# A change to a kernel

A Trainium2 kernel in Tile. Each change is traced through the code before it is run; then its result is given, and at the end why.

## The inputs

From the reference program:

~~~python
D_MODEL = 1024
BATCH = 1
SEQ = 1024
DEPTH = 1
DEC_BATCH = 8
DEC_SEQ = 1
PAST_LEN = 512
PAGE_SIZE = 128
D_MIX = D_MODEL
HEAD_DIM = 64
D_NSA = D_MIX // 2
N_HEADS = D_NSA // HEAD_DIM
N_KV = 2
GROUP = N_HEADS // N_KV
D_KV = 2 * N_KV * HEAD_DIM
CMP_BLOCK = 64
N_SELECT = 16
WINDOW = 512
Q_BLOCK = 64
D_POOL = D_MIX // 4
POOL_WINDOWS = (2, 4, 8, 16)
N_POOL_GROUPS = 4
POOL_GROUP_DIM = D_POOL // N_POOL_GROUPS
POOL_MAX = 16
D_GMLP = D_MIX - D_NSA - D_POOL
N_GMLP_GROUPS = 4
GMLP_GROUP_DIM = D_GMLP // N_GMLP_GROUPS
CHUNK = 128
D_IN = 2 * D_NSA + 3 * D_KV + 3 * N_HEADS + 2 * D_POOL + 3 * D_GMLP
EPS = 1e-6
NEG_INF = -1e30
SEL_FORCED = 1e4
SEL_INVALID = -1e4
kernel_name = 'hymba_nsa_pool_gmlp_step'
_first_inputs = setup_inputs
_narrow_inputs = setup_inputs
~~~

The reference program's inputs, by name, type and shape:

~~~text
x_prompt: float32 [1, 1024, 1024]
x_sample: float32 [8, 1, 1024]
cache_kv_cmp: float32 [1, 40, 128, 2, 2, 64]
cache_kv_sel: float32 [1, 40, 128, 2, 2, 64]
cache_kv_win: float32 [1, 8, 512, 2, 2, 64]
state_pool: float32 [1, 8, 15, 256]
page_table: int32 [8, 4]
norm_pre: float32 [1, 1024]
w_in: float32 [1, 1024, 3096]
cmp_pe: float32 [1, 2, 64, 64]
cmp_w1: float32 [1, 2, 64, 64]
cmp_w2: float32 [1, 2, 64, 64]
pool_w: float32 [1, 4, 64, 64]
pool_scale: float32 [1, 256]
gmlp_norm: float32 [1, 256]
gmlp_ws: float32 [1, 4, 128, 128]
gmlp_bs: float32 [1, 4, 128]
w_out: float32 [1, 1024, 1024]
norm_post: float32 [1, 1024]
~~~

## The kernel

This version passes the check below. Parts that the changes do not touch are left out, as marked.

~~~python
from contextlib import ExitStack
from inspect import isgeneratorfunction
import numpy as np
import concourse.bass as bass
import concourse.tile as tile
from concourse import mybir
from concourse._compat import with_exitstack
F32 = mybir.dt.float32
F16 = mybir.dt.float16
I32 = mybir.dt.int32
AF = mybir.ActivationFunctionType
ALU = mybir.AluOpType
AX = mybir.AxisListType
NT = 1032
CH = 344
# ... lines 16 to 18 left out
(G_KSK, G_KWK, G_KSV, G_KWV, G_Q, G_KCK, G_KCV, G_ZC0, G_U0, G_ZC1, G_U1,
 G_PIN0, G_ZB0, G_PIN1, G_ZB1, G_V0, G_ZA) = (0, 1, 2, 3, 4, 8, 9, 10, 11, 12, 13, 14, 15, 16, 17, 18, 19)
CP = {}
CT = {}
CE = {}
CD = {}
def _lay(table, items):
    o = 0
    for name, n in items:
        table[name] = (o, n)
        o += n
    return o
NCT = _lay(CT, [("ts", 1024), ("tw", 640)])
NCP = _lay(CP, [("tc", 128), ("mc", 128), ("sl", 8), ("bm", 8),
                ("cnt", 32), ("qsc", 4)])
# ... lines 34 to 40 stand in the diff
    nc = tc.nc
    V, S, G, Y = nc.vector, nc.scalar, nc.gpsimd, nc.sync
    PS = bass.MemoryType.PSUM
    fp = ctx.enter_context(tc.tile_pool(name="fp", bufs=2, space=PS))
    sp = ctx.enter_context(tc.tile_pool(name="sp", bufs=2, space=PS))
    op = ctx.enter_context(tc.tile_pool(name="op", bufs=2, space=PS))
    C = tc.alloc_tile_pool(name="C", bufs=1, side="left")
    W = tc.alloc_tile_pool(name="W", bufs=1, side="left")
    X = tc.alloc_tile_pool(name="X", bufs=1, side="left")
    RW = tc.alloc_tile_pool(name="RW", bufs=1, side="right")
    D = tc.alloc_tile_pool(name="D", bufs=1, side="right")
    ctx.enter_context(tc.manual_schedule())
    def mm(out, l, r, st, en):
        nc.tensor.matmul(out, lhsT=l, rhs=r, start=st, stop=en)
# ... lines 55 to 83 left out
    live = [0]
    now = [0.0]
    pool = [0.0]
    def later(us):
        pool[0] = max(pool[0], now[0]) + us
        return pool[0]
    def until(t):
        while now[0] < t:
            yield
# ... lines 93 to 119 left out
    cpt = C.tile([128, NCP], F32, name="cpt")
    ctt = C.tile([128, NCT], F32, name="ctt")
    cdt = C.tile([128, NCD], F32, name="cdt")
    bstt = C.tile([128, 256], F32, name="bstt")
    gnb = D.tile([128, 256], F32, name="gnb")
# ... lines 125 to 127 left out
    kl = [C.tile([128, NT], F16, name=f"kl{b}") for b in range(2)]
    vn = [C.tile([128, 18, 128], F16, name=f"vn{b}") for b in range(2)]
    mxg = C.tile([128, 2, 2, NT], F16, name="mxg")
    vnh = C.tile([128, 2, 8, 256], F16, tag="mxp", name="vnh")
# ... lines 132 to 144 left out
    one1 = C.tile([128, 128], F32, name="one1")
    oda = C.tile([128, 64], F32, name="oda")
    psc2 = C.tile([128, 2], F32, name="psc2")
    R = X.tile([128, NT], F32, name="R")
    xh = [X.tile([128, NT], F16, name=f"xh{k}") for k in range(8)]
    xl = [X.tile([128, NT], F16, name=f"xl{k}") for k in range(8)]
    cet = D.tile([128, NCE], F32, name="cet")
    ssq = D.tile([128, 8], F32, name="ssq")
    nhalf32 = D.tile([128, 32], F32, name="nhalf32")
    pett = D.tile([128, 128], F32, name="pett")
# ... lines 155 to 159 left out
    ptt = D.tile([1, 32], I32, name="ptt")
    knw = [D.tile([128, 2, 8], F16, name=f"knw{b}") for b in range(2)]
    igd = D.tile([128, 2], F32, name="igd")
    def ccp(name):
        o, n = CP[name]
        return cpt[:, o:o + n]
    def ccd(name):
        o, n = CD[name]
        return cdt[:, o:o + n]
    def cce(name):
        o, n = CE[name]
        return cet[:, o:o + n]
    def t32(name, shape=None, dt=F32):
        return W.tile(shape or [128, NT], dt, tag="t32", name=name, bufs=5)
    pet = pett.rearrange("p (r c) -> p r c", r=2)
    bst = bstt.rearrange("p (f i) -> p f i", f=2)
    w1b = [swl[:, :, 0:128], swl[:, :, 128:256]]
    w2k = swl[:, :, 256:512]
    w2v = swl[:, :, 512:576]
# ... lines 179 to 191 stand in the diff
    def split_w(gi):
        raw = raws.pop(gi)
        if gi == "vg":
            ws = D.tile([128, 2, 8, 152], F16, tag="vs", name="wsvg", bufs=1)
            parts = ((raw[0], 0, 128), (raw[1], 128, 152))
# ... lines 197 to 202 stand in the diff
                later(3.8)
                G.tensor_scalar(r, r, 64.0, None, ALU.mult)
                G.tensor_tensor(ws[:, 1, :, a:b], r, ws[:, 0, :, a:b], ALU.subtract)
            else:
                V.scalar_tensor_tensor(ws[:, 1, :, a:b], r, 64.0, ws[:, 0, :, a:b], ALU.mult, ALU.subtract)
        wsp[gi] = ws
    def hilo(hi, lo, src):
        S.activation(hi, src, AF.Copy)
        V.tensor_tensor(lo, src, hi, ALU.subtract)
    xraw = {}
    def load_x(k):
        xraw[k] = t32(f"xr{k}")
        Y.dma_start(xraw[k], A["xT"][k])
    def split_x(k):
        x = xraw[k]
        g = ccd("gpre")[:, k:k + 1]
        S.activation(xh[k], x, AF.Copy, scale=g)
        V.scalar_tensor_tensor(xl[k], x, g, xh[k], ALU.mult, ALU.subtract)
    def sq_x(k):
# ... lines 222 to 230 stand in the diff
        if n not in pgv:
            pgv[n] = Y.value_load(ptt[0:1, n:n + 1], min_val=0, max_val=39)
        return bass.ds(pgv[n], 1)
    draw = {}
    def load_cmp(b):
        t = D.tile([128, 2, 512], F32, tag="draw", name=f"cr{b}", bufs=2)
        for j in range(4):
            Y.dma_start(t[:, :, j * 128:(j + 1) * 128],
                        A["ccmp"][page(b, j)].rearrange("o p (r c) -> (o p) r c", r=2))
        draw["c", b] = t
    def load_kv(kv, b):
        t = D.tile([128, 2, 512], F32, tag="draw", name=f"{kv}r{b}", bufs=2)
        for j in range(4):
            Y.dma_start(t[:, 0, j * 128:(j + 1) * 128],
                        A["csel" + kv][page(b, j)].rearrange("o p c -> (o p) c"))
        Y.dma_start(t[:, 1], A["cwin" + kv][b])
        draw[kv, b] = t
    dloads = [("c", b) for b in range(8)] + [("k", b) for b in range(8)] + [("v", b) for b in range(8)]
    def nxt_load():
        if dloads:
            kind, b = dloads.pop(0)
            if kind == "c":
                load_cmp(b)
            else:
                load_kv(kind, b)
    def dhl(name):
        return D.tile([128, 2, 1024], F16, tag="dhl", name=name, bufs=2)
    def small_w():
        for o, n, dst in ((0, 832, swl), (832, 256, wpl)):
            r = D.tile([128, n], F32, tag="draw", name=f"swr{o}", bufs=2)
            Y.dma_start(r, A["sw"][:, o:o + n])
            S.activation(dst[:, 0], r, AF.Copy, scale=64.0)
            V.scalar_tensor_tensor(dst[:, 1], r, 64.0, dst[:, 0], ALU.mult, ALU.subtract)
        r2 = D.tile([128, 4, 128], F32, tag="draw", name="swr2", bufs=2)
        Y.dma_start(r2, A["sw"][:, 1088:1600].rearrange("p (g i) -> p g i", g=4))
        V.tensor_tensor(r2, r2, cce("tril").unsqueeze(1).to_broadcast([128, 4, 128]), ALU.mult)
        r2f = r2.rearrange("p g i -> p (g i)")
        S.activation(wst[:, 0], r2f, AF.Copy, scale=64.0)
        V.scalar_tensor_tensor(wst[:, 1], r2f, 64.0, wst[:, 0], ALU.mult, ALU.subtract)
# ... lines 270 to 285 stand in the diff
        c0 = c * CH
        mm(ps, ws[:, 0, k], xh[k][:, c0:c0 + CH], st, False)
        mm(ps, ws[:, 0, k], xl[k][:, c0:c0 + CH], False, False)
# ... lines 289 to 325 stand in the diff
    ssd = D.tile([8, 1], F32, name="ssd")
    rsd = D.tile([8, 1], F32, name="rsd")
    V.tensor_scalar(ssq, pq[:, 0:8], 1.0 / 1024, EPS, ALU.mult, ALU.add)
# ... lines 329 to 346 stand in the diff
    V.tensor_scalar(psc2, ccd("psc"), 1.0 / 128, None, ALU.mult)
    def evac(t, ps, c, scale):
        c0 = c * CH
        V.scalar_tensor_tensor(t[:, c0:c0 + CH], ps, scale, R[:, c0:c0 + CH], ALU.mult, ALU.mult)
    def post_k(b, t):
        G.dma_start(A[("o_ks", "o_kw")[b]][0], t)
        kh = t32(f"kh{b}", [128, NT], F16)
        S.activation(kh, t, AF.Copy)
        V.tensor_tensor(kl[b], t, kh, ALU.subtract)
        for d in range(2):
            for k in range(2):
                G.dma_start(ka[b][d * 64:d * 64 + 64, k], kh[k * 64:k * 64 + 64, 0:1024])
        V.tensor_copy(knw[b][:, 0], kh[:, 1024:NT])
        V.tensor_copy(knw[b][:, 1], kl[b][:, 1024:NT])
    def post_v(b, t):
        G.dma_start(A[("o_ks", "o_kw")[b]][1], t)
        vh = D.tile([128, 2, 1152], F16, tag="vs", name=f"vh{b}", bufs=1)
        G.memset(vh[:, :, NT:1152], 0.0)
        hilo(vh[:, 0, :NT], vh[:, 1, :NT], t)
        Y.dma_start_transpose(out=vn[b], in_=vh.rearrange("p a c -> p (a c)"))
    def post_q(g, t):
        tv = t[:, 0:1024].rearrange("p (i c) -> p i c", c=128)
        for k in range(2):
            a = k * 64
            S.activation(qa[a:a + 64, :, 2 * g + k], tv[a:a + 64], AF.Copy)
        V.tensor_copy(qd32[:, g], t[:, 1024:NT])
        for k in range(2):
            a, b = k * 64, 64 - k * 64
            V.tensor_tensor(qa[b:b + 64, :, 2 * g + k], tv[a:a + 64], qa[a:a + 64, :, 2 * g + k], ALU.subtract)
    for gg, b in ((g0, 0), (g1, 1)):
# ... lines 377 to 380 left out
    order = [G_KSV, G_KWV, G_V0, "vg", G_Q, G_Q + 1, G_Q + 2, G_Q + 3, G_KCK, G_KCV,
             G_ZA, G_ZA + 1, G_ZA + 2, G_ZA + 3,
# ... lines 383 to 385 left out
    def prefetch(gi):
        if gi in nxt:
            split_w(nxt[gi])
        if gi in nx2:
            load_w(nx2[gi])
    def tgroup(gi, scale, post, pre=None):
# ... lines 392 to 394 left out
        prefetch(gi)
        ws = wsp[gi]
        t = t32(f"t{gi}")
        for c in range(3):
            if c == 0 and pre is not None:
                evac(t, pre, c, scale)
                continue
            ps = fp.tile([128, 512], F32, tag="f", name=f"ps{gi}_{c}")[:, :CH]
            for k in range(8):
                t_mms(ps, ws, c, k, k == 0, k == 7)
            def done(c=c, ps=ps):
                evac(t, ps, c, scale)
# ... lines 407 to 409 left out
    def compress(jobs, nm, fin):
        ps = sp.tile([128, 1024], F32, tag="s", name=f"cps{nm}")
        for q, (r, hl, c0, dst) in enumerate(jobs):
            o = ps[:, q * 512:q * 512 + 512]
            mm(o, w1b[r][:, 0], hl[:, 0, c0:c0 + 512], True, False)
            mm(o, w1b[r][:, 0], hl[:, 1, c0:c0 + 512], False, False)
            mm(o, w1b[r][:, 1], hl[:, 0, c0:c0 + 512], False, True)
        def done():
            th = D.tile([128, 1024], F32, tag="th", name=f"th{nm}", bufs=1)
            S.activation(th, ps, AF.Tanh, scale=1.0 / 128)
            V.scalar_tensor_tensor(th, th, 1.0, ps, ALU.add, ALU.mult)
            for q, (r, hl, c0, dst) in enumerate(jobs):
                V.tensor_reduce(dst, th[:, q * 512:q * 512 + 512].rearrange("p (n c) -> p n c", c=64), AX.X, ALU.add)
            hold[fin] = 1
        return 1.3, done
    chl = {}
    def add_pe(b):
        x = draw["c", b]
        for r in range(2):
            xv = x[:, r].rearrange("p (n c) -> p n c", c=64)
            G.tensor_tensor(xv, xv, pet[:, r].unsqueeze(1).to_broadcast([128, 8, 64]), ALU.add)
# ... lines 431 to 437 stand in the diff
        add_pe(0)
        add_pe(1)
        prep("c", 0)
        yield 0, None
        for b in range(8):
            if b < 6:
                add_pe(b + 2)
            if b < 7:
                prep("c", b + 1)
            hl = chl.pop(("c", b))
            yield compress([(r, hl, r * 512, ms[:, r, b * 8:b * 8 + 8]) for r in range(2)], f"d{b}", f"cd{b}")
    kchl = {}
    def post_kc(r, t):
        G.dma_start(A["o_kc"][r], t)
        x = t32(f"xk{r}", [128, 1024])
        V.tensor_tensor(x.rearrange("p (n c) -> p n c", c=64), t[:, 0:1024].rearrange("p (n c) -> p n c", c=64),
                        pet[:, r].unsqueeze(1).to_broadcast([128, 16, 64]), ALU.add)
        hl = t32(f"kch{r}", [128, 2, 1024], F16)
        hilo(hl[:, 0], hl[:, 1], x)
        kchl[r] = hl
    def prompt_cmp():
        for r in range(2):
            yield compress([(r, kchl[r], h * 512, mp[:, r, h * 8:h * 8 + 8]) for h in range(2)], f"p{r}", f"cp{r}")
        need("cp0", "cp1")
        mph = D.tile([128, 2, 2, 16], F16, name="mph")
        for r in range(2):
            S.activation(mph[:, r, 0], mp[:, r], AF.Copy, scale=2.0 ** -7)
            V.scalar_tensor_tensor(mph[:, r, 1], mp[:, r], 2.0 ** -7, mph[:, r, 0], ALU.mult, ALU.subtract)
        mv = D.tile([128, 2, 4, 2, 16], F16, name="mv")
        V.memset(mv, 0.0)
        for k in range(2):
            for h in range(2):
                V.tensor_copy(mv[k * 64:k * 64 + 64, h, :, k],
                              mph[k * 64:k * 64 + 64, 1, h].unsqueeze(1).to_broadcast([64, 4, 16]))
# ... lines 472 to 484 left out
        def done():
            kf = kca.rearrange("p h k n -> p h (k n)")
            S.activation(kf[:, 0], ps[:, 0:32], AF.Copy, scale=2.0 ** -12)
            V.memset(kf[:, 1], 0.0)
            for k in range(2):
                r, c = slice(k * 64, k * 64 + 64), slice(k * 16, k * 16 + 16)
                V.scalar_tensor_tensor(kf[r, 1, c], ps[r, c], 2.0 ** -12, kf[r, 0, c], ALU.mult, ALU.subtract)
            vc = D.tile([128, 64], F32, name="vc")
            S.activation(vc, o2, AF.Copy, scale=2.0 ** -12)
            vb = t32("vb", [128, 8, 64])
            V.tensor_tensor(vb, vc.unsqueeze(1).to_broadcast([128, 8, 64]),
                            ccp("bm").unsqueeze(2).to_broadcast([128, 8, 64]), ALU.mult)
            hilo(vbd[:, 0], vbd[:, 1], vb.rearrange("p s d -> p (s d)"))
            hold["kvc"] = 1
        yield 0.35, done
    def cmp_attn(bt):
        yield from wait("kvc", "invg")
# ... lines 502 to 511 left out
        def done():
# ... lines 513 to 517 left out
            m = W.tile([128, 32], F32, tag="cm", name=f"cm{bt}", bufs=1)
            m3 = m.rearrange("p (i s) -> p i s", s=8)
            mb = m.unsqueeze(2).to_broadcast([128, 32, 16])
            V.tensor_tensor(t, ps.rearrange("p (i s n) -> p i s n", s=8, n=16),
                            tab.unsqueeze(2).to_broadcast(B4), ALU.add)
            yield
            V.tensor_reduce(m, tf, AX.X, ALU.max)
            V.tensor_tensor(tf, tf, mb, ALU.subtract)
            tq = t.rearrange("p i s n -> p i (s n)")
            V.tensor_tensor(t, t, ccp("sl").unsqueeze(1).unsqueeze(3).to_broadcast(B4), ALU.mult)
            S.activation(tq, tq, AF.Exp)
            yield
            V.tensor_tensor(t, t, mk.unsqueeze(2).to_broadcast(B4), ALU.mult)
# ... lines 531 to 535 left out
            hl = t32(f"chl{bt}", [128, 2, 512], F16)
            tt = t.rearrange("p i s n -> p (i s n)")
            S.activation(hl[:, 0], tt, AF.Copy)
            yield
            V.tensor_tensor(hl[:, 1], tt, hl[:, 0], ALU.subtract)
            Y.dma_start_transpose(out=pct[:, bt * 8:bt * 8 + 8], in_=hl.rearrange("p h c -> p (h c)"))
            hold[f"pct{bt}"] = 1
            grab(-2)
        yield 1.7, done
    def dec_q():
        V.memset(qd, 0.0)
        for k in range(2):
            a = k * 64
            src = qd32[a:a + 64].rearrange("p g b -> p b g")
            V.tensor_copy(qd[a:a + 64, 0, :, k * 4:k * 4 + 4], src)
            V.tensor_tensor(qd[a:a + 64, 1, :, k * 4:k * 4 + 4], src, qd[a:a + 64, 0, :, k * 4:k * 4 + 4],
                            ALU.subtract)
    qdf = [qd[:, h].rearrange("p b h -> p (b h)") for h in range(2)]
    def dec_gates():
# ... lines 555 to 562 stand in the diff
        for k in range(8):
            mm(ps[0:64, 0:24], xdr[:, 0, k], ws[:, 0, k, 128:152], k == 0, False)
            mm(ps[0:64, 0:24], xdr[:, 1, k], ws[:, 0, k, 128:152], False, False)
            mm(ps[0:64, 0:24], xdr[:, 0, k], ws[:, 1, k, 128:152], False, k == 7)
        def done():
            gt = D.tile([64, 8, 3], F32, name="gt")
            gs = D.tile([64, 3], F32, name="gs")
            rr = D.tile([64, 8], F32, name="rr")
            rc = D.tile([64, 1], F32, name="rc")
            V.tensor_tensor(rr, R[0:64, 1024:NT], cce("oneh")[0:64], ALU.mult)
            V.tensor_reduce(rc, rr, AX.X, ALU.add)
            V.tensor_scalar(rc, rc, -1.0 / 64, None, ALU.mult)
            V.tensor_tensor(gt, ps[0:64, 0:24].rearrange("p (s j) -> p s j", j=3),
                            cce("gsel")[0:64].rearrange("p (s j) -> p s j", j=3), ALU.mult)
            V.tensor_reduce(gs, gt.rearrange("p s j -> p j s"), AX.X, ALU.add)
            S.activation(gs, gs, AF.Exp, scale=rc)
# ... lines 579 to 584 left out
    def dec_k():
        st = sp.tile([128, 2, 8, 4, 16], F32, tag="s", name="st")
        for b in range(8):
# ... lines 588 to 591 left out
            hl = chl.pop(("k", b))
            for br in range(2):
                for j in range(4):
                    c0 = br * 512 + j * 128
                    mm(st[:, br, b, j], hl[:, 0, c0:c0 + 128], qd[:, :, b], True, False)
                    mm(st[:, br, b, j, 0:8], hl[:, 1, c0:c0 + 128], qd[:, 0, b], False, True)
            def done(b=b):
                both = D.tile([128, 2, 4, 16, 8], F32, tag="th", name="stl", bufs=1)
                lo, sts = both[:, 0], both[:, 1]
                for br in range(2):
                    lb = lo[:, :, br * 8:br * 8 + 8].rearrange("p j b h -> p b j h")
                    S.activation(lb, st[:, br, :, :, 8:16], AF.Copy)
# ... lines 604 to 607 left out
    def dec_soft():
        prep("v", 0)
        mdh = D.tile([128, 2, 2, 64], F16, name="mdh")
        for r in range(2):
            S.activation(mdh[:, r, 0], ms[:, r], AF.Copy, scale=2.0 ** -7)
            V.scalar_tensor_tensor(mdh[:, r, 1], ms[:, r], 2.0 ** -7, mdh[:, r, 0], ALU.mult, ALU.subtract)
        mdd = D.tile([128, 2, 2, 64], F16, name="mdd")
        for h in range(2):
            V.tensor_copy(mdd[:, h], mdh[:, 1, h].unsqueeze(1).to_broadcast([128, 2, 64]))
# ... lines 617 to 629 left out
        def done_a():
            S.activation(kcd[:, 0], ps[:, 0:64], AF.Copy, scale=2.0 ** -12)
            V.scalar_tensor_tensor(kcd[:, 1], ps[:, 0:64], 2.0 ** -12, kcd[:, 0], ALU.mult, ALU.subtract)
            S.activation(vcd[:, 0], ps[:, 64:192], AF.Copy, scale=2.0 ** -12)
            V.scalar_tensor_tensor(vcd[:, 1], ps[:, 64:192], 2.0 ** -12, vcd[:, 0], ALU.mult, ALU.subtract)
# ... lines 635 to 638 left out
        s2 = sp.tile([128, 1024], F32, tag="s", name="s2")
        for br in range(2):
            o = s2[br * 64:br * 64 + 64, 512:520]
# ... lines 642 to 644 left out
        for j in range(4):
            nc.tensor.transpose(s2[:, j * 128:j * 128 + 128], sts[:, j].rearrange("p b h -> p (b h)"), cce("ident"))
        def done_b():
            pd = D.tile([128, 640], F32, tag="th", name="pd", bufs=1)
            V.tensor_tensor_reduce(pd[:, 0:520], s2[:, 0:520], cce("td"), cce("nsl"), 3e38, ALU.add, ALU.min,
                                   sm[:, 0:1])
            S.activation(pd[:, 0:520], pd[:, 0:520], AF.Exp, bias=sm[:, 0:1], scale=-1.0, accum_out=sm[:, 1:2])
# ... lines 652 to 656 left out
            S.activation(ph[:, 0, 0:520], pd[:, 0:520], AF.Copy, scale=sm[:, 1:2])
            yield
            V.scalar_tensor_tensor(ph[:, 1, 0:520], pd[:, 0:520], sm[:, 1:2], ph[:, 0, 0:520],
                                   ALU.mult, ALU.subtract)
            ptd = D.tile([128, 10, 128], F16, name="ptd")
            Y.dma_start_transpose(out=ptd, in_=ph.rearrange("p h c -> p (h c)"))
# ... lines 663 to 669 left out
        def done_c():
# ... lines 671 to 673 left out
            S.activation(pc, pc, AF.Exp, bias=sm[0:64, 2:3], scale=-1.0, accum_out=sm[0:64, 3:4])
# ... lines 675 to 678 left out
            S.activation(pch[:, 0], pc, AF.Copy, scale=sm[0:64, 3:4])
            V.scalar_tensor_tensor(pch[:, 1], pc, sm[0:64, 3:4], pch[:, 0], ALU.mult, ALU.subtract)
            pcd = D.tile([128, 1, 64], F16, name="pcd")
            Y.dma_start_transpose(out=pcd, in_=pch.rearrange("p h c -> p (h c)"))
            hold["pcd"] = pcd
        yield 0.15, done_c
    def dec_v():
# ... lines 686 to 688 left out
        for b in range(8):
            if b < 7:
                prep("v", b + 1)
            hl = chl.pop(("v", b))
            if b == 0:
# ... lines 694 to 697 left out
                p2 = pcd[:, 0]
                mm(od[:, 0], vcd[:, 0], p2, False, False)
                mm(od[:, 0], vcd[0:64, 1], p2[0:64], False, False)
            for br in range(2):
                for j in range(4):
# ... lines 703 to 705 left out
                    mm(od[:, :, b * 8:b * 8 + 8], hl[:, 0, c0:c0 + 128], ptd[:, j:j + 6:5, q0:q0 + 8], False, False)
                    mm(od[:, 0, b * 8:b * 8 + 8], hl[:, 1, c0:c0 + 128], ptd[:, j, q0:q0 + 8], False, en)
            def done():
                t = D.tile([128, 64], F32, name="odt")
                S.activation(t, od[:, 1], AF.Copy)
                V.tensor_tensor(oda, od[:, 0], t, ALU.add)
            yield 0.45, (done if b == 7 else None)
    def n_mms(ps, ws, i, c0, n):
        for k in range(8):
            a, l = xh[k][:, i * 128:i * 128 + 128], xl[k][:, i * 128:i * 128 + 128]
            mm(ps, a, ws[:, 0, k, c0:c0 + n], k == 0, False)
            mm(ps, l, ws[:, 0, k, c0:c0 + n], False, False)
            mm(ps, a, ws[:, 1, k, c0:c0 + n], False, k == 7)
    def d_mms(ps, ws, c0):
        for k in range(8):
            w0, w1 = ws[:, 0, k, c0:c0 + 128], ws[:, 1, k, c0:c0 + 128]
            mm(ps, w0, xh[k][:, 1024:NT], k == 0, False)
            mm(ps, w0, xl[k][:, 1024:NT], False, False)
            mm(ps, w1, xh[k][:, 1024:NT], False, k == 7)
    yza_t = {}
    def vgroup():
        big = C.tile([128, 2, 8, 256], F32, tag="yza", name="vbig")
        yza_t["v"] = big
        v32 = big[:, 0]
        ws = wsp[G_V0]
        for h in range(2):
            ps = fp.tile([128, 4, 128], F32, tag="f", name=f"v0ps{h}")
            for t4 in range(4):
                n_mms(ps[:, t4], ws, h * 4 + t4, 0, 128)
            def done_0(h=h, ps=ps):
                S.activation(v32[:, h * 4:h * 4 + 4, 0:128], ps, AF.Copy, scale=1.0 / 64)
            yield 5.4, done_0
            prefetch((G_V0, "vg")[h])
        wg = wsp["vg"]
        ps = fp.tile([128, 512], F32, tag="f", name="vdps")
        d_mms(ps[:, 0:8], ws, 0)
        d_mms(ps[:, 8:16], wg, 0)
        def done_d(ps=ps):
            V.scalar_tensor_tensor(vnd, ps[:, 0:16].rearrange("p (f b) -> p f b", f=2), 1.0 / 64,
                                   R[:, 1024:NT].unsqueeze(1).to_broadcast([128, 2, 8]), ALU.mult, ALU.mult)
# ... lines 746 to 754 left out
        def done_s(ps=ps):
            vf = vnd.rearrange("p f b -> p (f b)")
            V.tensor_scalar(sqd, ps[:, 0:16], 1.0 / 64, EPS, ALU.mult, ALU.add)
            G.tensor_tensor(sqd, sqd, nhalf32[:, 0:16], ALU.pow)
# ... lines 759 to 763 left out
            G.dma_start(A["o_gvs"], vnd)
        yield 0.1, done_s
        for i0, n in ((0, 3), (3, 3), (6, 2)):
# ... lines 767 to 770 left out
            def done_1(i0=i0, n=n, pv=pv):
                S.activation(v32[:, i0:i0 + n, 128:256], pv[:, :, 0:128], AF.Copy, scale=1.0 / 64)
                for t in range(n):
                    S.activation(invg[:, i0 + t].rearrange("p s j -> p (s j)"), pv[:, t, 128:152], AF.Exp,
                                 scale=rsn[:, i0 + t:i0 + t + 1])
                if i0 == 6:
                    V.tensor_scalar(invg, invg, 1.0, 2.0 ** -10, ALU.add, ALU.mult)
                    hold["invg"] = 1
                    return vnorm()
            yield 1.6 * n, done_1
    def vnorm():
        big = yza_t.pop("v")
        v32, sq = big[:, 0], big[:, 1]
        S.activation(sq, v32, AF.Square)
        yield
        ss = D.tile([128, 8, 4], F32, name="vss")
        V.tensor_reduce(ss, sq.rearrange("p t (g c) -> p (t g) c", c=64), AX.X, ALU.add)
        r2 = D.tile([128, 8], F32, name="vr2")
        V.tensor_tensor(r2, rst, rst, ALU.mult)
        V.tensor_tensor(ss, ss, r2.unsqueeze(2).to_broadcast([128, 8, 4]), ALU.mult)
# ... lines 791 to 807 stand in the diff
        if c == 0:
            need("vn")
            yza_t["z"] = C.tile([128, 8, 512], F32, tag="yza", name="yza")
        yza = yza_t["z"]
        ws = wsp[G_ZA + c]
        def half(h):
            ps = fp.tile([128, 4, 128], F32, tag="f", name=f"zps{c}{h}")
            for t4 in range(4):
                n_mms(ps[:, t4], ws, h * 4 + t4, 0, 128)
                if t4 == 1:
                    yield 2.7, None
            def done():
                for t4 in range(4):
                    i = h * 4 + t4
                    S.activation(yza[:, i, c * 128:c * 128 + 128], ps[:, t4], AF.Tanh, scale=rsh[:, i:i + 1])
# ... lines 823 to 825 left out
        yield from half(1)
        ps = fp.tile([128, 512], F32, tag="f", name=f"zdps{c}")
        d_mms(ps[:, 0:8], ws, 0)
        def done_d():
            zt = C.tile([128, 2, 8], F32, tag="zt", name=f"zt{c}", bufs=2)
            V.scalar_tensor_tensor(zt[:, 0], ps[:, 0:8], 1.0 / 64, R[:, 1024:NT], ALU.mult, ALU.mult)
            S.activation(zt[:, 1], zt[:, 0], AF.Tanh, scale=0.5)
# ... lines 833 to 836 left out
        yield from half(0)
    def dec_mix():
# ... lines 839 to 845 left out
        hilo(md[:, 0], md[:, 1], t)
        yield 0, None
    def post_silu(nm):
        def f(t):
# ... lines 850 to 853 left out
            S.activation(y, t, AF.Tanh, scale=0.5)
# ... lines 855 to 857 left out
            else:
                G.tensor_scalar(y, y, 1.0, None, ALU.add)
                G.tensor_tensor(y, y, t, ALU.mult)
                yield from until(later(4.0))
# ... lines 862 to 865 left out
    def post_u(f2):
        def f(t):
            while f"zc{f2}" not in hold:
                yield
            G.tensor_tensor(t, t, hold.pop(f"zc{f2}"), ALU.mult)
            grab(-1)
            yield from until(later(2.3))
            hold[f"w{f2}"] = t
        return f
    def gmlp(f2):
        yield from wait("vn", f"w{f2}")
# ... lines 877 to 880 left out
        def fin():
            V.tensor_scalar(yc[:, 1024:NT], vnd[:, f2], ccd("ws0")[:, f2:f2 + 1], ccd("bs0")[:, f2:f2 + 1],
                            ALU.mult, ALU.add)
            G.tensor_tensor(yc, yc, hold.pop(f"w{f2}"), ALU.mult)
            grab(-1)
            yield from until(later(2.3))
            yield
            S.activation(mxg[:, f2, 0], yc, AF.Copy)
            G.tensor_tensor(mxg[:, f2, 1], yc, mxg[:, f2, 0], ALU.subtract)
            grab(-1)
            yield from until(later(3.3))
            hold[f"mxg{f2}"] = 1
        for h in range(2):
            ps = fp.tile([128, 4, 128], F32, tag="f", name=f"gp{f2}{h}")
            for n4 in range(4):
                n = h * 4 + n4
                for g2 in range(2):
                    g = f2 * 2 + g2
                    o = ps[g2 * 64:g2 * 64 + 64, n4]
                    l0, l1 = vnh[:, 0, n, g * 64:g * 64 + 64], vnh[:, 1, n, g * 64:g * 64 + 64]
# ... lines 901 to 904 left out
            def done(h=h, ps=ps):
                y4 = yc[:, h * 512:h * 512 + 512].rearrange("p (n i) -> p n i", i=128)
                V.scalar_tensor_tensor(y4, ps, 1.0 / 64, bst[:, f2].unsqueeze(1).to_broadcast([128, 4, 128]),
# ... lines 908 to 911 left out
    def post_pin(f2):
        def f(t):
# ... lines 914 to 916 left out
            if "mx" not in hold:
                hold["mx"] = C.tile([128, 2, 2, NT], F16, tag="mxp", name="mxp")
            hl = hold["mx"][:, f2]
            dsh = W.tile([128, 8, 16], F32, tag="dsh", name=f"dsh{f2}", bufs=1)
            Y.dma_start(dsh[:, :, 0:15], A["stT"][f2])
            G.dma_start(A["o_pp"][f2], t[:, 1009:1024])
            for h in range(2):
# ... lines 924 to 928 left out
                if h == 0:
                    G.memset(ab[:, :, 0:16], 0.0)
                    G.tensor_copy(a[:, 16:17], t[:, 0:1])
                    G.tensor_tensor(a[:, 17:528], t[:, 1:512], t[:, 0:511], ALU.add)
                else:
                    G.tensor_tensor(a[:, 2:528], t[:, 498:1024], t[:, 497:1023], ALU.add)
                if f2 == 0:
                    G.tensor_tensor(b[64:128, 16:528], a[64:128, 16:528], a[64:128, 14:526], ALU.add)
                else:
                    l4, l8 = (16, 16) if h == 0 else (4, 8)
                    G.tensor_tensor(b[:, l4:528], a[:, l4:528], a[:, l4 - 2:526], ALU.add)
                    G.tensor_tensor(a[:, l8:528], b[:, l8:528], b[:, l8 - 4:524], ALU.add)
                    G.tensor_tensor(b[64:128, 16:528], a[64:128, 16:528], a[64:128, 8:520], ALU.add)
                yield from until(later(4.8 if f2 else 2.4))
                df = a[:, 16:528]
                c = slice(h * 512, h * 512 + 512)
                for k in range(2):
# ... lines 946 to 949 left out
                    if h == 0:
                        n0 = 16
                        V.tensor_tensor(df[r, 0:16], src[r, 16:32], ccp("cnt")[r, f2 * 16:f2 * 16 + 16], ALU.mult)
                        V.tensor_tensor(df[r, 0:16], df[r, 0:16], t[r, 0:16], ALU.subtract)
                    V.scalar_tensor_tensor(df[r, n0:], src[r, 16 + n0:528], 1.0 / w, t[r, h * 512 + n0:h * 512 + 512],
                                           ALU.mult, ALU.subtract)
                S.activation(hl[:, 0, c], df, AF.Copy)
                if h == 1:
                    dd = W.tile([128, 2, 8], F32, tag="sd", name=f"sd{f2}", bufs=1)
                    V.tensor_copy(dsh[:, :, 15], t[:, 1024:NT])
                    G.dma_start(A["o_ps"][f2], dsh[:, :, 1:16])
                    for k in range(2):
# ... lines 962 to 964 left out
                        V.scalar_tensor_tensor(dd[r, 1], dd[r, 0], 1.0 / w, t[r, 1024:NT], ALU.mult, ALU.subtract)
                    S.activation(hl[:, 0, 1024:NT], dd[:, 1], AF.Copy)
                yield
                G.tensor_tensor(hl[:, 1, c], df, hl[:, 0, c], ALU.subtract)
                tend = later(1.2)
                grab(-1)
            V.tensor_tensor(hl[:, 1, 1024:NT], dd[:, 1], hl[:, 0, 1024:NT], ALU.subtract)
            grab(-1)
            hold["pin"] = 0
            yield from until(tend)
            hold[f"dh{f2}"] = 1
        return f
    def poolmm(f2):
        yield from wait(f"dh{f2}", f"zb{f2}")
        mxp = hold["mx"]
        hl = mxp[:, f2]
        y = hold.pop(f"zb{f2}")
        w = wpl[:, :, f2 * 128:f2 * 128 + 128]
        def fin():
            S.activation(mxp[:, f2, 0], y, AF.Copy)
            G.tensor_tensor(mxp[:, f2, 1], y, mxp[:, f2, 0], ALU.subtract)
            grab(-1)
            yield from until(later(3.3))
            hold[f"mxp{f2}"] = 1
        for c in range(3):
            ps = fp.tile([128, 512], F32, tag="f", name=f"pp{f2}{c}")[:, :CH]
            c0 = c * CH
            mm(ps, w[:, 0], hl[:, 0, c0:c0 + CH], True, False)
            mm(ps, w[:, 0], hl[:, 1, c0:c0 + CH], False, False)
            mm(ps, w[:, 1], hl[:, 0, c0:c0 + CH], False, True)
            def done(c=c, c0=c0, ps=ps):
                V.scalar_tensor_tensor(y[:, c0:c0 + CH], ps, psc2[:, f2:f2 + 1], y[:, c0:c0 + CH],
# ... lines 997 to 1000 left out
    qs = ccp("qsc")
    def weave(main, side, per):
        owed = 0.0
        while True:
            c = chunk(main)
            if c is None:
                return
            bg_step()
            owed += c
            while side and owed >= per:
                owed -= per
                if chunk(side[0]) is None:
                    side.pop(0)
                    continue
# ... lines 1015 to 1020 stand in the diff
    weave(vgroup(), side, PARAM["p0"])
    side.append(dec_gates())
    for g in range(4):
        weave(group_q(g), side, PARAM["p1"])
    flush()
    dec_q()
    side += [dec_k(), dec_soft()]
    weave(tgroup(G_KCK, 1.0 / 64, lambda t: post_kc(0, t)), side, PARAM["p2"])
    weave(tgroup(G_KCV, 1.0 / 64, lambda t: post_kc(1, t)), side, PARAM["p2"])
    side += [prompt_cmp(), dec_v()]
    Y.dma_start(ctt, A["ct"])
    for c in range(4):
        weave(zagroup(c), side, PARAM["p3"])
# ... lines 1034 to 1037 left out
    AT = tc.alloc_tile_pool(name="AT", bufs=1, side="right", reuse_waits="tile")
    outp = {}
    live[0] = 0
# ... lines 1041 to 1044 left out
    def qk(u):
        i, s0, nh = u
        nt = i + 1 + min(i + 1, 5)
        P = AT.tile([128, nh, nt * 128], F32, tag="P", name=f"P{i}_{s0}", bufs=2)
        sm = AT.tile([128, nh, 4], F32, tag="sm", name=f"sm{i}_{s0}", bufs=4)
        for h in range(nh):
# ... lines 1051 to 1055 left out
            banks = []
            for br, n, o in spans(i):
                T = n * 128
# ... lines 1059 to 1068 left out
                banks.append((ps, z))
            for (br, n, o), (ps, z) in zip(spans(i), banks):
                T = n * 128
# ... lines 1072 to 1075 left out
                S.activation(p, p, AF.Exp, bias=sm[:, h, br:br + 1], scale=-1.0, accum_out=sm[:, h, 2 + br:3 + br])
        return P, sm
    def norm_a(u, P, sm):
# ... lines 1079 to 1082 left out
        H = AT.tile([128, 2, nh, nt * 128], F16, tag="H", name=f"H{i}_{s0}", bufs=2)
        for h in range(nh):
            for br, n, o in spans(i):
                c = slice(o * 128, (o + n) * 128)
                S.activation(H[:, 0, h, c], P[:, h, c], AF.Copy, scale=sm[:, h, 2 + br:3 + br])
        return H
    def norm_b(u, P, sm, H):
        i, s0, nh = u
        nt = i + 1 + min(i + 1, 5)
        for h in range(nh):
            for br, n, o in spans(i):
                c = slice(o * 128, (o + n) * 128)
                V.scalar_tensor_tensor(H[:, 1, h, c], P[:, h, c], sm[:, h, 2 + br:3 + br], H[:, 0, h, c],
                                       ALU.mult, ALU.subtract)
        pt = AT.tile([128, 2 * nh * nt, 128], F16, tag="T", name=f"T{i}_{s0}", bufs=3)
        Y.dma_start_transpose(out=pt, in_=H.rearrange("p a h c -> p (a h c)"))
        return pt
    obank = {}
    def pv(u, pt):
# ... lines 1102 to 1106 left out
        for h in range(nh):
# ... lines 1108 to 1111 left out
            for br, n, off in spans(i):
                for j in range(n):
                    kt = i + 1 - n + j
                    q = h * nt + off + j
                    mm(o, pt[:, q], vn[br][:, kt:kt + 10:9, c], first, False)
                    first = False
                    mm(o[:, 0:64], pt[:, nh * nt + q], vn[br][:, kt, c], False, False)
# ... lines 1119 to 1126 left out
    def combine(i, h):
        ob = obank.pop((i, h)).rearrange("p (s h d) -> p s h d", h=2, d=64)
        c = slice(h * 256, h * 256 + 256)
        t = AT.tile([128, 4, 64], F32, tag="mt", name=f"mt{i}_{h}", bufs=1)
        S.activation(t, ob[:, :, 1], AF.Copy, scale=rsc[:, i:i + 1])
# ... lines 1132 to 1134 left out
        if h == 0:
            hold["mh"] = AT.tile([128, 2, 512], F16, tag="mh", name=f"mh{i}", bufs=1)
        hl = hold["mh"]
        S.activation(hl[:, 0, c], tf, AF.Copy)
        yield
        V.tensor_tensor(hl[:, 1, c], tf, hl[:, 0, c], ALU.subtract)
        if h == 1:
            Y.dma_start_transpose(out=qa[:, i], in_=hl.rearrange("p a c -> p (a c)"))
# ... lines 1143 to 1145 left out
    def open_out():
        X.release()
        outp["O"] = tc.alloc_tile_pool(name="O", bufs=1, side="left", reuse_waits="tile")
# ... lines 1149 to 1157 left out
    def load_wo(q, pool=None):
        f = forder[q]
        if pool is None:
            wor[f] = RW.tile([128, 1024], F32, tag="raw", name=f"wor{f}", bufs=1)
# ... lines 1162 to 1164 left out
        later(1.5)
        wot[f] = now[0] + 5.0
        G.dma_start(wor[f], A["wo"][f])
    def split_wo():
        todo = list(range(1, 8))
        def more():
            while todo and sum(free):
# ... lines 1172 to 1174 left out
                elif busy():
# ... lines 1176 to 1182 left out
        for q, f in enumerate(forder):
# ... lines 1184 to 1186 left out
            raw = wor.pop(f)
            w = outp["O"].tile([128, 2, 1024], F16, name=f"wo{f}")
            S.activation(w[:, 0], raw, AF.Copy, scale=64.0)
            V.scalar_tensor_tensor(w[:, 1], raw, 64.0, w[:, 0], ALU.mult, ALU.subtract)
# ... lines 1191 to 1196 left out
            if q == 1:
                Y.dma_start(outp["gpb"], A["gpb"])
# ... lines 1199 to 1203 left out
    def mixl(f, hl, i):
        if f < 4:
            return hold[f"ma{i}"][:, hl * 4 + f]
        t = hold["mx"] if f < 6 else mxg
        return t[:, (f - 4) % 2, hl, i * 128:i * 128 + 128]
    def outproj(i):
        O = outp["O"]
        xr = O.tile([128, 1024], F32, tag="xr", name=f"xr{i}", bufs=1)
        Y.dma_start(xr, A["xn"][i * 128:(i + 1) * 128])
        sq = O.tile([128, 4], F32, tag="sq", name=f"sq{i}", bufs=2)
# ... lines 1214 to 1217 left out
        def fin():
            o32 = rows[0]
            G.tensor_tensor(sq[:, 2:3], sq[:, 0:1], sq[:, 1:2], ALU.add)
            G.tensor_scalar(sq[:, 2:3], sq[:, 2:3], 1.0 / 1024, 4096 * EPS, ALU.mult, ALU.add)
# ... lines 1222 to 1226 left out
        for n in range(2):
            ps = fp.tile([128, 512], F32, tag="f", name=f"op{i}{n}")
            c = slice(n * 512, n * 512 + 512)
            for q, f in enumerate(forder):
                while f not in wo:
                    yield 0, None
                yield from wait(("mxg0", "mxg1", "mxp1", "mxp0")[q] if q < 4 else f"ma{i}")
# ... lines 1234 to 1247 left out
    def dec_out():
        yield from wait("mxp0", "mxp1", "mxg0", "mxg1")
# ... lines 1250 to 1277 left out
        yield from wait("dsq")
# ... lines 1279 to 1297 left out
    def take(budget):
        banks = 0
# ... lines 1300 to 1307 left out
        if c:
            budget -= c
            banks = 1
# ... lines 1311 to 1368 left out
def _consts():
    f = np.float32
    p = np.arange(128)[:, None]
    cp = np.zeros((128, NCP), f)
    ce = np.zeros((128, NCE), f)
# ... lines 1374 to 1425 left out
def _layout(inp):
# ... lines 1427 to 1442 left out
    wt = [ks[:, :128], kw[:, :128], ks[:, 128:], kw[:, 128:]]
# ... lines 1444 to 1454 left out
    ws = a["gmlp_ws"][0]
# ... lines 1456 to 1490 left out
def kernel(**inputs):
# ... lines 1492 to 1495 left out
    A = {}
    for k, v in arrays.items():
        A[k[3:-5]] = nc.dram_tensor(k, v.shape, mybir.dt.from_np(v.dtype), kind="ExternalInput").ap()
    for k, shape in _SPEC.items():
        A[k] = nc.dram_tensor(f"{k}_dram", shape, F32, kind="ExternalOutput").ap()
# ... lines 1501 to 1507 left out
    pr = lambda n: kv[n][:1024][None, None]
# ... lines 1509 to 1516 left out
~~~

## The check

Each version is built for the chip and then run in the instruction-level simulator with its race detector on. The run must end, and the outputs must be finite and agree with the reference within bounds. A version can fail by a data race, a semaphore race, a deadlock, NaN or inf, wrong values, a read of memory that it has not written, or a refusal by the build. The simulator fills memory that was never written with NaN and refuses most reads of bytes that still belong to an earlier tile. Tile gives a tile its slot at its first write; tiles of one tag take their slots in the order in which the code first writes them, while other ready work may be reordered; a deadlock over slots is found when the kernel is built.

## Change 1, to the kernel above

~~~diff
--- before.py
+++ after.py
@@ -34,7 +34,7 @@
 NCE = _lay(CE, [("ident", 128), ("bones", 128), ("tril", 128), ("oneh", 8), ("td", 520), ("tcd", 64),
                 ("gsel", 24), ("nsl", 1)])
 NCD = _lay(CD, [("gpre", 8), ("gpost", 8), ("psc", 2), ("gn", 2), ("ws0", 2), ("bs0", 2)])
-PARAM = {"s1": 5.6, "s2": 5.4, "banks": 2, "p0": 4.0, "p1": 4.0, "p2": 1.8, "p3": 2.5}
+PARAM = {"s1": 5.2, "s2": 5.4, "banks": 2, "gp": "v", "p0": 4.0, "p1": 4.0, "p2": 1.8, "p3": 2.5}
 NCX = 128 + 256 + 256
 @with_exitstack
 def tile_hymba(ctx: ExitStack, tc: tile.TileContext, A: dict):
@@ -179,13 +179,21 @@
     w2b = [swl[:, :, 576:704], swl[:, :, 704:832]]
     raws = {}
     wsp = {}
+    early = (G_KWK, G_KWV, "vg", G_Q + 1, G_Q + 3, G_KCV, G_ZA + 1, G_ZA + 3)
     def load_w(gi):
-        raw = D.tile([128, 8, 128], F32, tag="draw", name=f"raw{gi}", bufs=2) if gi == G_KWK else RW.tile([128, 8, 128], F32, tag="raw", name=f"raw{gi}", bufs=1)
+        if gi in early:
+            raw = D.tile([128, 8, 128], F32, tag="rawd", name=f"raw{gi}", bufs=1)
+        else:
+            raw = RW.tile([128, 8, 128], F32, tag="raw", name=f"raw{gi}", bufs=1)
         if gi == "vg":
             Y.dma_start(raw, A["wvg"][:, :, 0:128])
             rg = D.tile([128, 8, 24], F32, name="rawg")
             Y.dma_start(rg, A["wvg"][:, :, 128:152])
             raw = (raw, rg)
+        elif gi == G_KSK:
+            Y.dma_start(raw[:, 0:2], A["wt"][gi][:, 0:2])
+            load_x(0)
+            Y.dma_start(raw[:, 2:8], A["wt"][gi][:, 2:8])
         else:
             Y.dma_start(raw, A["wt"][gi])
         raws[gi] = raw
@@ -197,6 +205,14 @@
         else:
             ws = X.tile([128, 2, 8, 128], F16, tag="ws", name=f"ws{gi}", bufs=2)
             parts = ((raw, 0, 128),)
+            if gi == G_KSK:
+                for k0, k1 in ((0, 2), (2, 8)):
+                    S.activation(ws[:, 0, k0:k1], raw[:, k0:k1], AF.Copy, scale=64.0)
+                    V.scalar_tensor_tensor(ws[:, 1, k0:k1], raw[:, k0:k1], 64.0, ws[:, 0, k0:k1],
+                                           ALU.mult, ALU.subtract)
+                    if k0 == 0:
+                        split_x(0)
+                parts = ()
         for r, a, b in parts:
             S.activation(ws[:, 0, :, a:b], r, AF.Copy, scale=64.0)
             if "attn" in hold:
@@ -222,9 +238,12 @@
         x = xraw.pop(k)
         if k == 0:
             S.activation(acc, x, AF.Square)
+            return
+        if k in (2, 5):
+            G.tensor_tensor(x, x, x, ALU.mult)
         else:
             S.activation(x, x, AF.Square)
-            (V if k > 5 else G).tensor_tensor(acc, acc, x, ALU.add)
+        (G if k in (1, 3, 4) else V).tensor_tensor(acc, acc, x, ALU.add)
     pgv = {}
     def page(b, j):
         n = b * 4 + j
@@ -270,16 +289,14 @@
     S.dma_start(cdt, A["cd"])
     acc = t32("acc")
     load_w(G_KSK)
-    load_x(0)
-    load_w(G_KWK)
     load_x(1)
     load_x(2)
+    load_x(3)
+    Y.dma_start(ptt, A["pt"])
     V.memset(nhalf, -0.5)
     V.memset(nhalf32, -0.5)
     V.memset(one1, 1.0)
     split_w(G_KSK)
-    split_x(0)
-    split_w(G_KWK)
     pa = [sp.tile([128, 1024], F32, tag="s", name=f"pa{i}") for i in range(2)]
     pf = [fp.tile([128, 512], F32, tag="f", name=f"pf{i}") for i in range(2)]
     def t_mms(ps, ws, c, k, st, en):
@@ -289,37 +306,31 @@
         mm(ps, ws[:, 1, k], xh[k][:, c0:c0 + CH], False, en)
     g0 = [pa[0][:, 0:CH], pa[0][:, 512:512 + CH], pf[0][:, :CH]]
     g1 = [pa[1][:, 0:CH], pa[1][:, 512:512 + CH], pf[1][:, :CH]]
-    ws0, ws1 = wsp[G_KSK], wsp[G_KWK]
+    ws0 = wsp[G_KSK]
     for k in range(8):
         if k < 7:
             split_x(k + 1)
         sq_x(k)
-        if k + 3 < 8:
-            load_x(k + 3)
+        if k + 4 < 8:
+            load_x(k + 4)
+        if k == 2:
+            load_w(G_KWK)
+        if k == 4:
+            load_w(G_KSV)
+            Y.dma_start(cet, A["ce"])
+        if k == 5:
+            split_w(G_KWK)
+        if k == 7:
+            load_w(G_KWV)
         for c in range(3):
             t_mms(g0[c], ws0, c, k, k == 0, k == 7)
-        for c in range(3):
-            t_mms(g1[c], ws1, c, k, k == 0, k == 7)
-        if k == 3:
-            load_w(G_KSV)
-        if k == 5:
-            Y.dma_start(cet, A["ce"])
-        if k == 6:
-            split_w(G_KSV)
-            load_w(G_KWV)
-    small_w()
-    Y.dma_start(cpt, A["cp"])
-    Y.dma_start(ptt, A["pt"])
-    Y.dma_start(pett, A["cx"][:, 0:128])
-    nxt_load()
-    nxt_load()
-    Y.dma_start(gnb, A["cx"][:, 128:384])
-    Y.dma_start(bstt, A["cx"][:, 384:640])
-    ws2 = wsp[G_KSV]
-    p2 = op.tile([128, 512], F32, tag="o", name="p2")
-    pq = op.tile([128, 512], F32, tag="o", name="pq")
-    for k in range(4):
-        t_mms(p2[:, :CH], ws2, 0, k, k == 0, False)
+        for b in range(k * 4, k * 4 + 4):
+            page(b // 4, b % 4)
+    ws1 = wsp[G_KWK]
+    for k in range(8):
+        t_mms(g1[0], ws1, 0, k, k == 0, k == 7)
+    pq = pf[0][:, 352:361]
+    pr2 = pf[0][:, 368:376]
     for i in range(8):
         mm(pq[:, i:i + 1], acc[:, i * 128:i * 128 + 128], one1[:, 0:1], True, True)
     mm(pq[0:8, 8:9], acc[:, 1024:NT], one1[:, 0:1], True, True)
@@ -329,18 +340,32 @@
     G.tensor_tensor(rst, ssq, nhalf[:, 0:8], ALU.pow)
     V.tensor_scalar(ssd, pq[0:8, 8:9], 1.0 / 1024, EPS, ALU.mult, ALU.add)
     G.tensor_tensor(rsd, ssd, nhalf[0:8, 0:1], ALU.pow)
+    split_w(G_KSV)
     dg = t32("dg", [128, 8, 128])
     V.tensor_tensor(dg, cce("ident").unsqueeze(1).to_broadcast([128, 8, 128]),
                     rst.unsqueeze(2).to_broadcast([128, 8, 128]), ALU.mult)
     dgd = D.tile([8, 8], F32, name="dgd")
     V.tensor_scalar(dgd, cce("ident")[0:8, 0:8], rsd, None, ALU.mult)
-    for k in range(4, 8):
-        t_mms(p2[:, :CH], ws2, 0, k, False, k == 7)
-    for q, (a, b, l, r) in enumerate(((0, 512, one1, dg[:, 0:4]), (512, 1024, one1, dg[:, 4:8]),
-                                      (1024, NT, one1[0:8], dgd))):
-        pr = op.tile([128, 512], F32, tag="o", name=f"pr{q}")
-        mm(pr[:, 0:b - a], l, r if q == 2 else r.rearrange("p a b -> p (a b)"), True, True)
-        S.activation(R[:, a:b], pr[:, 0:b - a], AF.Copy)
+    for c in (1, 2):
+        for k in range(8):
+            t_mms(g1[c], ws1, c, k, k == 0, k == 7)
+    prs = [op.tile([128, 512], F32, tag="o", name=f"pr{q}") for q in range(2)]
+    mm(prs[0], one1, dg[:, 0:4].rearrange("p a b -> p (a b)"), True, True)
+    mm(prs[1], one1, dg[:, 4:8].rearrange("p a b -> p (a b)"), True, True)
+    mm(pr2, one1[0:8], dgd, True, True)
+    S.activation(R[:, 0:512], prs[0], AF.Copy)
+    S.activation(R[:, 512:1024], prs[1], AF.Copy)
+    V.tensor_copy(R[:, 1024:NT], pr2)
+    ws2 = wsp[G_KSV]
+    p2 = op.tile([128, 512], F32, tag="o", name="p2")
+    for k in range(8):
+        t_mms(p2[:, :CH], ws2, 0, k, k == 0, k == 7)
+    Y.dma_start(cpt, A["cp"])
+    Y.dma_start(pett, A["cx"][:, 0:128])
+    nxt_load()
+    nxt_load()
+    Y.dma_start(gnb, A["cx"][:, 128:384])
+    Y.dma_start(bstt, A["cx"][:, 384:640])
     V.tensor_scalar(rsn, rst, -1.0 / 64, None, ALU.mult)
     V.tensor_scalar(rsh, rst, 1.0 / 128, None, ALU.mult)
     V.tensor_scalar(rsc, rst, 2.0 ** -17, None, ALU.mult)
@@ -431,7 +456,9 @@
     def prep(kind, b):
         x = draw.pop((kind, b))
         hl = dhl(f"{kind}h{b}")
-        hilo(hl[:, 0], hl[:, 1], x.rearrange("p r c -> p (r c)"))
+        xf = x.rearrange("p r c -> p (r c)")
+        S.activation(hl[:, 0], xf, AF.Copy)
+        (G if kind in PARAM["gp"] else V).tensor_tensor(hl[:, 1], xf, hl[:, 0], ALU.subtract)
         chl[kind, b] = hl
         nxt_load()
     def dec_cmp():
@@ -555,8 +582,9 @@
         xdr = D.tile([128, 2, 8, 64], F16, tag="th", name="xdr", bufs=1)
         for h, xx in ((0, xh), (1, xl)):
             for k in range(8):
-                V.tensor_copy(xdr[:, h, k].rearrange("p (b h) -> p b h", h=8),
+                G.tensor_copy(xdr[:, h, k].rearrange("p (b h) -> p b h", h=8),
                               xx[k][:, 1024:NT].unsqueeze(2).to_broadcast([128, 8, 8]))
+        yield 0, None
         yield 0, None
         ws = wsp["vg"]
         ps = op.tile([128, 512], F32, tag="o", name="gps")
@@ -791,17 +819,16 @@
         V.tensor_scalar(ss, ss, 1.0 / 64, EPS, ALU.mult, ALU.add)
         ssf = ss.rearrange("p t g -> p (t g)")
         G.tensor_tensor(ssf, ssf, nhalf32, ALU.pow)
-        yield
-        yield
+        yield from until(later(8.0))
         V.tensor_tensor(ss, ss, rst.unsqueeze(2).to_broadcast([128, 8, 4]), ALU.mult)
         v4 = v32.rearrange("p t (g c) -> p (t g) c", c=64)
         V.tensor_tensor(v4, v4, ssf.unsqueeze(2).to_broadcast([128, 32, 64]), ALU.mult)
-        yield
-        V.tensor_tensor(v32, v32, gnb.unsqueeze(1).to_broadcast([128, 8, 256]), ALU.mult)
+        G.tensor_tensor(v32, v32, gnb.unsqueeze(1).to_broadcast([128, 8, 256]), ALU.mult)
+        yield from until(later(6.0))
         S.activation(vnh[:, 0], v32, AF.Copy)
-        yield
-        V.tensor_tensor(vnh[:, 1], v32, vnh[:, 0], ALU.subtract)
+        G.tensor_tensor(vnh[:, 1], v32, vnh[:, 0], ALU.subtract)
         G.dma_start(A["o_gv"], v32[:, 7])
+        yield from until(later(6.0))
         hold["vn"] = 1
     def zagroup(c):
         prefetch(G_ZA + c)
@@ -1015,6 +1042,7 @@
                 bg_step()
     def group_q(g):
         return tgroup(G_Q + g, qs[:, g:g + 1], lambda t: post_q(g, t))
+    small_w()
     side = [dec_cmp()]
     weave(tgroup(G_KSV, 1.0 / 64, lambda t: post_v(0, t), pre=p2[:, :CH]), side, PARAM["p0"])
     weave(tgroup(G_KWV, 1.0 / 64, lambda t: post_v(1, t)), side, PARAM["p0"])
~~~

### Trace

1. Hunks in order.
   - PARAM: `s1` becomes 5.2 and `gp` = "v" is new.
   - `load_w`: a new tag `rawd` in pool D (bufs=1, 4096 B) for the `early` groups. G_KWK leaves tag `draw`. G_KSK loads in two pieces with `load_x(0)` between them.
   - `split_w`: G_KSK is split in two pieces with `split_x(0)` between them.
   - `sq_x`: squares and sums are redistributed over G, S and V.
   - Preamble: three more x loads, and `ptt` loaded early.
   - Main k loop: g0 only. The loads of KWK, KSV, `cet` and KWV move, and `page` is called 32 times. `small_w()` leaves this area.
   - `pq` and `pr2` become columns of `pf[0]`. The g1 matmuls come later, `pr0`/`pr1` and `p2` use pool `op`, and the `cpt`, `pett`, two `nxt_load()`, `gnb` and `bstt` loads come after them.
   - `prep`: the low half goes to G for kind "v".
   - `dec_gates`: the copies go to G, with one more yield.
   - `vnorm`: two operations move to G, with timed yields.
   - `small_w()` is now called just before `side = [dec_cmp()]`.

2. Tag `t32`, five slots. The order of first writes is xr0 (inside `load_w(G_KSK)`), xr1, xr2, xr3, then `acc` at `sq_x(0)`, which makes five. At k=0 `load_x(4)` needs xr0's slot. Its readers `split_x(0)` and `sq_x(0)` are already written above it. At k=1 xr5 follows `sq_x(1)`; at k=3 xr7 follows `sq_x(3)`, which reads xr3. `split_x(4)` at k=3 finds xr4 loaded. This order holds.

3. `sq_x` by k: k=0 writes `acc` and returns. k=2 and 5 square on G and add on V. k=1, 3, 4 square on S and add on G. k=6, 7 square on S and add on V. Every operand is SBUF fp32, legal for G, and the eight squares are each summed once.

4. Weight buffers. `raw`: KSK, then KSV at k=4 after KSK was split. `rawd`: KWK at k=2, split at k=5, then KWV at k=7. Tag `ws` with two slots: KSK, KWK, then KSV in KSK's slot. KSV's split is written after the k=7 matmuls of g0, the last readers of KSK's weights. The later prefetch of KWV needs KWK's slot, and the g1 matmuls stand before it. No cycle arises here.

5. Is `pq = pf[0][:, 352:361]` safe beside g0[2]? g0[2] is columns 0 to 343, with its group stopped at k=7 before the first `pq` matmul. The Trainium skill's PSUM page says a starting matmul clears bits over the bank and leaves data, so the finished sums survive. `pr2` at 368:376 overlaps neither. No accumulating matmul into g0[2] follows. In `op`, `pr0` and `pr1` fill two slots, and `p2` takes pr0's after the S copy into R, which is written before it. Closed.

6. `page(b // 4, b % 4)` gives n = 0..31, four per k, all after `Y.dma_start(ptt, ...)`. The earlier code also cached 32 values before the first "k" load reused page 0, so the number of live registers does not grow.

7. Tag `draw`, two slots: who writes it first, and in which order? `raw{G_KWK}` has gone. The first users are now the two `nxt_load()` calls after `p2`. `dloads` begins ("c",0), ("c",1), so `load_cmp(0)` and `load_cmp(1)` run `t = D.tile(..., tag="draw", name=f"cr{b}", bufs=2)` and write cr0 and cr1. Both slots are now held.

8. When are cr0 and cr1 read for the last time? By `hilo`'s replacement in `prep("c", 0)` and `prep("c", 1)`, preceded by `add_pe`. These stand only in the body of `dec_cmp`, a generator. `side = [dec_cmp()]` creates it, and the first `weave` advances it.

9. Between them now stands `small_w()`. Its first trip does `r = D.tile([128, n], F32, tag="draw", name=f"swr{o}", bufs=2)` and `Y.dma_start(r, A["sw"][:, o:o + n])`. That is the third first write of the tag, and it needs cr0's slot. cr0 is released only after `S.activation(hl[:, 0], xf, AF.Copy)` and the V subtraction of `prep("c", 0)`.

10. Can those readers run ahead? The whole kernel is under `ctx.enter_context(tc.manual_schedule())`, with `later`/`until` placing work by hand, so the queues should keep the order written. On S, the next instruction after the stuck DMA is `S.activation(dst[:, 0], r, AF.Copy, scale=64.0)`, which waits for swr0. `prep("c", 0)`'s activation is behind it on S, and the Trainium skill calls the ScalarE queue strict FIFO. The cycle is: swr0's DMA waits for cr0's release, cr0's release waits for an S instruction, that S instruction is behind one that waits for swr0's DMA.

11. Did the old order avoid it? There `small_w()` stood before both `nxt_load()` calls: swr0, swr832, swr2 each released inside `small_w`, then cr0 and cr1. The move reverses that. Unprinted lines 377 to 380 are in the g0/g1 evacuation loop. `prep` is called in `dec_cmp`, which is defined below that loop, so nothing there can be seen to release cr0.

12. Remaining places. `prep` on G for "v" reads and writes SBUF only. `xdr` copied on G is SBUF to SBUF. In `vnorm`, G multiplies `v32` before S reads it, and Tile draws those waits; `gnb` is loaded. Pool D gains 4096 B per partition from `rawd`; several tiles of C and D are in left-out lines, so the total cannot be formed and a refusal for space stays possible but unshown.

13. Weighing: data flow, PSUM sharing and weight slots hold up. The slot cycle on `draw` is certain in written order, and only a scheduler free to pull `prep("c", 0)` ahead of `small_w` would escape it; `manual_schedule` speaks against that. The forecast is a deadlock over slots, found when the kernel is built.

Verdict before the run: it deadlocks (chance of passing: 7 in 100).

### Result

The version deadlocked.

~~~text
DeadlockException: Deadlock detected!
Tile swr0_750 (needed by I-751, InstDMACopy from kernel.py::280) is waiting for a slot of tag 'draw' of pool 'D' (bufs=2); all of that tag's slots are held by cr0_706, cr1_711.
If the tiles on a line above must be live at the same time, raise bufs= for their tag or give some of them another tag.
  line 1529, in kernel: with tile.TileContext(nc) as tc:
~~~

## Trying a fix

Steps 7 to 10 found it: `swr0_750` needs a `draw` slot in pool D (bufs=2) while `cr0_706` and `cr1_711` hold both. The repair must write the `small_w()` tiles first; moving both `nxt_load()` calls behind it keeps its new place.

~~~diff
--- before.py
+++ after.py
@@ -363,6 +363,4 @@
     Y.dma_start(cpt, A["cp"])
     Y.dma_start(pett, A["cx"][:, 0:128])
-    nxt_load()
-    nxt_load()
     Y.dma_start(gnb, A["cx"][:, 128:384])
     Y.dma_start(bstt, A["cx"][:, 384:640])
@@ -1044,4 +1042,6 @@
         return tgroup(G_Q + g, qs[:, g:g + 1], lambda t: post_q(g, t))
     small_w()
+    nxt_load()
+    nxt_load()
     side = [dec_cmp()]
     weave(tgroup(G_KSV, 1.0 / 64, lambda t: post_v(0, t), pre=p2[:, :CH]), side, PARAM["p0"])
~~~

The tag is now written as swr0, swr832, swr2, cr0, cr1. Every slot is freed by instructions inside `small_w()`, before the next tile needs it, and both page loads still precede `dec_cmp`. No bytes or registers are added. A second slot cycle may have been hidden, for instance on tag `th` through the extra yield in `dec_gates`, and left-out lines keep the space total of pool D open. The repair is likely to pass. Chance of passing: 85 in 100.

The patched version passed the check.

The run confirms the new order of the tag and shows no second cycle on `th` and no refusal for space; nothing was run on a chip. The patch cures the fault for the check. It gives up the earlier place of the first two page loads, which now follow the weight loads of `small_w()`. "The repair must write the `small_w()` tiles first" is too strong: a separate tag for those tiles would also break this cycle, if pool D has room.

## Why change 1 failed

Tile gives a slot at the first write, and tiles of one tag are first written in code order. So when all slots are held, the last readers of the tile whose slot is needed must not have to wait for the next tile's first write, whether through queue order behind that write or its consumers, or through data. The check's description states the slot rule. Before the change, `small_w()` stood ahead of both `nxt_load()` calls, and each of its tiles has its readers inside it.

On a chip. The build stops while the instructions are being ordered, so no program exists and nothing reaches a chip.

The trace in hindsight. The forecast was right, with the real cause. Steps 7 to 9 decided it. Step 1 is false in "three more x loads": only `load_x(3)` is new in the preamble, because `load_x(0)` moved into `load_w`, and `load_x(1)` and `load_x(2)` were there before. Step 10 guessed at what `manual_schedule` does, and step 13 leaned on it; the result bears out that the readers did not run ahead. Step 11 touched left-out lines of the evacuation loop, and the message shows cr0 still held. Step 12's space doubt rested on left-out tiles; the patched version keeps `rawd`, so the build has room.

To carry over. When a helper that allocates tiles of a shared tag is moved later, list that tag's first writes in the new code order against its bufs. In straight code, outside any `If`, loop or `tc.block()`, it is enough that the last uses of the tile whose slot is needed are written before the next first write. Where they are written later, as in a generator advanced later, check that nothing makes them wait for that write.
